# Splitting the final layer-norm output of token tile 6 into column halves interleaved with the last Vector-engine steps

A Trainium2 kernel in raw Bass, reviewed for correctness before it was run.

## The reference

~~~python
import math
import jax, jax.numpy as jnp
from jax import lax
import numpy as np
D_MODEL = 1024
BATCH = 1
SEQ = 512
DEPTH = 1
DEC_BATCH = 1
DEC_SEQ = 1024
PAST_LEN = 128
HEAD_DIM = 64
N_HEADS = D_MODEL // HEAD_DIM
A_HEADS = N_HEADS // 2
A_KV_HEADS = 2
A_GROUP = A_HEADS // A_KV_HEADS
A_RADIUS = 128
B_HEADS = N_HEADS - A_HEADS
B_DILATIONS = ((128, 1), (512, 4), (2048, 16))
A_WIDTH = A_HEADS * HEAD_DIM
A_KV_WIDTH = A_KV_HEADS * HEAD_DIM
B_WIDTH = B_HEADS * HEAD_DIM
MIX_WIDTH = A_WIDTH + B_WIDTH
IN_WIDTH = A_WIDTH + 2 * A_KV_WIDTH + 3 * B_WIDTH
N_EXPERTS = 16
N_GROUPS = 4
EXPERTS_PER_GROUP = N_EXPERTS // N_GROUPS
TOP_K = 2
D_EXPERT = 256
D_SHARED = 256
DEEPNORM_ALPHA = (2 * DEPTH) ** 0.25
DEEPNORM_BETA = (8 * DEPTH) ** -0.25
LN_EPS = 1e-5
RMS_EPS = 1e-6
kernel_name = "hybrid_bidir_window_dilated_moe_encoder"
def alibi_slopes():
    h = jnp.arange(1, N_HEADS + 1, dtype=jnp.float32)
    return jnp.exp2(-8.0 * h / N_HEADS)
def layer_norm(x, g, b):
    xf = x.astype(jnp.float32)
    mu = xf.mean(-1, keepdims=True)
    var = jnp.square(xf - mu).mean(-1, keepdims=True)
    return ((xf - mu) * lax.rsqrt(var + LN_EPS) * g.astype(jnp.float32) + b.astype(jnp.float32)).astype(x.dtype)
def rms_norm(x, g):
    xf = x.astype(jnp.float32)
    ms = jnp.square(xf).mean(-1, keepdims=True)
    return (xf * lax.rsqrt(ms + RMS_EPS) * g.astype(jnp.float32)).astype(x.dtype)
def banded_attention(q, k, v, radius, slopes, dist_scale, sink=None):
    bsz, L, G, R, hd = q.shape
    blk = radius
    nb = -(-L // blk)
    Lp = nb * blk
    qb = jnp.pad(q, ((0, 0), (0, Lp - L), (0, 0), (0, 0), (0, 0))).reshape(bsz, nb, blk, G, R, hd).astype(jnp.float32)
    padk = ((0, 0), (blk, Lp - L + blk), (0, 0), (0, 0))
    kp = jnp.pad(k, padk).reshape(bsz, nb + 2, blk, G, hd).astype(jnp.float32)
    vp = jnp.pad(v, padk).reshape(bsz, nb + 2, blk, G, hd).astype(jnp.float32)
    def band(t):
        return jnp.concatenate([t[:, :-2], t[:, 1:-1], t[:, 2:]], axis=2)
    kb, vb = band(kp), band(vp)
    s = jnp.einsum('bnqgrd,bnkgd->bngrqk', qb, kb) * (hd ** -0.5)
    qpos = jnp.arange(nb)[:, None] * blk + jnp.arange(blk)[None, :]
    kpos = (jnp.arange(nb)[:, None] - 1) * blk + jnp.arange(3 * blk)[None, :]
    rel = kpos[:, None, :] - qpos[:, :, None]
    valid = (jnp.abs(rel) <= radius) & (kpos[:, None, :] >= 0) & (kpos[:, None, :] < L)
    dist = jnp.abs(rel).astype(jnp.float32) * dist_scale
    s = s - slopes.astype(jnp.float32)[None, None, :, :, None, None] * dist[None, :, None, None]
    s = jnp.where(valid[None, :, None, None], s, -jnp.inf)
    m = s.max(-1)
    if sink is not None:
        sk = sink.astype(jnp.float32)[None, None, :, :, None]
        m = jnp.maximum(m, sk)
    p = jnp.exp(s - m[..., None])
    denom = p.sum(-1)
    if sink is not None:
        denom = denom + jnp.exp(sk - m)
    o = jnp.einsum('bngrqk,bnkgd->bnqgrd', p, vb) / jnp.transpose(denom, (0, 1, 4, 2, 3))[..., None]
    o = o.reshape(bsz, Lp, G, R, hd)[:, :L]
    lse = jnp.transpose(m + jnp.log(denom), (0, 1, 4, 2, 3)).reshape(bsz, Lp, G, R)[:, :L]
    return o, lse
def dilated_attention(q, k, v, slopes):
    bsz, L, H, hd = q.shape
    outs, lses = [], []
    for window, d in B_DILATIONS:
        Ld = L // d
        def strided(t):
            return t.reshape(bsz, Ld, d, H, hd).transpose(0, 2, 1, 3, 4).reshape(bsz * d, Ld, H, hd)
        o, lse = banded_attention(strided(q)[:, :, :, None], strided(k), strided(v),
                                  (window // 2) // d, slopes[:, None], float(d))
        outs.append(o.reshape(bsz, d, Ld, H, hd).transpose(0, 2, 1, 3, 4).reshape(bsz, L, H, hd))
        lses.append(lse.reshape(bsz, d, Ld, H).transpose(0, 2, 1, 3).reshape(bsz, L, H))
    w = jax.nn.softmax(jnp.stack(lses, 0), axis=0)
    return jnp.einsum('cblh,cblhd->blhd', w, jnp.stack(outs, 0))
def mixer(x, w_in, sink, norm_a, norm_b, w_out):
    bsz, L, _ = x.shape
    proj = x @ w_in
    cuts = [A_WIDTH, A_WIDTH + A_KV_WIDTH, A_WIDTH + 2 * A_KV_WIDTH,
            A_WIDTH + 2 * A_KV_WIDTH + B_WIDTH, A_WIDTH + 2 * A_KV_WIDTH + 2 * B_WIDTH]
    qa, ka, va, qb, kb, vb = jnp.split(proj, cuts, axis=-1)
    slopes = alibi_slopes()
    oa, _ = banded_attention(qa.reshape(bsz, L, A_KV_HEADS, A_GROUP, HEAD_DIM),
                             ka.reshape(bsz, L, A_KV_HEADS, HEAD_DIM),
                             va.reshape(bsz, L, A_KV_HEADS, HEAD_DIM),
                             A_RADIUS, slopes[0::2].reshape(A_KV_HEADS, A_GROUP), 1.0,
                             sink.reshape(A_KV_HEADS, A_GROUP))
    ob = dilated_attention(qb.reshape(bsz, L, B_HEADS, HEAD_DIM), kb.reshape(bsz, L, B_HEADS, HEAD_DIM),
                           vb.reshape(bsz, L, B_HEADS, HEAD_DIM), slopes[1::2])
    oa = rms_norm(oa.reshape(bsz, L, A_WIDTH).astype(x.dtype), norm_a)
    ob = rms_norm(ob.reshape(bsz, L, B_WIDTH).astype(x.dtype), norm_b)
    return jnp.concatenate([oa, ob], axis=-1) @ w_out
def moe(x, w_router, router_bias, w_gate, w_up, w_down, ws_gate, ws_up, ws_down):
    shp = x.shape
    xt = x.reshape(-1, shp[-1])
    scores = jax.nn.sigmoid((xt @ w_router).astype(jnp.float32))
    biased = scores + router_bias.astype(jnp.float32)
    group_score = lax.top_k(biased.reshape(-1, N_GROUPS, EXPERTS_PER_GROUP), TOP_K)[0].sum(-1)
    sel_group = jnp.argmax(group_score, axis=-1)
    in_group = (jnp.arange(N_EXPERTS) // EXPERTS_PER_GROUP)[None, :] == sel_group[:, None]
    _, idx = lax.top_k(jnp.where(in_group, biased, -jnp.inf), TOP_K)
    sel = jnp.take_along_axis(scores, idx, axis=-1)
    sel = sel / sel.sum(-1, keepdims=True)
    gates = (jax.nn.one_hot(idx, N_EXPERTS, dtype=jnp.float32) * sel[..., None]).sum(1)
    h = jax.nn.silu(jnp.einsum('nd,edf->nef', xt, w_gate)) * jnp.einsum('nd,edf->nef', xt, w_up)
    h = h * gates[..., None].astype(h.dtype)
    y = jnp.einsum('nef,efd->nd', h, w_down)
    shared = (jax.nn.silu(xt @ ws_gate) * (xt @ ws_up)) @ ws_down
    return (y + shared).reshape(shp)
def trunk(x, w_in, sink_a, norm_a, norm_b, w_out, ln1_g, ln1_b, w_router, router_bias,
          w_gate, w_up, w_down, ws_gate, ws_up, ws_down, ln2_g, ln2_b):
    for l in range(DEPTH):
        x = layer_norm(DEEPNORM_ALPHA * x + mixer(x, w_in[l], sink_a[l], norm_a[l], norm_b[l], w_out[l]),
                       ln1_g[l], ln1_b[l])
        x = layer_norm(DEEPNORM_ALPHA * x + moe(x, w_router, router_bias, w_gate[l], w_up[l], w_down[l],
                                                 ws_gate[l], ws_up[l], ws_down[l]),
                       ln2_g[l], ln2_b[l])
    return x
def setup_inputs(seed: int = 0) -> dict:
    key = jax.random.key(seed)
    ks = jax.random.split(key, 22)
    nrm = jax.random.normal
    f32 = jnp.float32
    col_scale = jnp.concatenate([
        jnp.ones((A_WIDTH + A_KV_WIDTH,), f32),
        jnp.full((A_KV_WIDTH,), DEEPNORM_BETA, f32),
        jnp.ones((2 * B_WIDTH,), f32),
        jnp.full((B_WIDTH,), DEEPNORM_BETA, f32)])
    return {
        "x_prompt": nrm(ks[0], (BATCH, SEQ, D_MODEL), f32),
        "x_sample": nrm(ks[1], (DEC_BATCH, DEC_SEQ, D_MODEL), f32),
        "w_in": nrm(ks[2], (DEPTH, D_MODEL, IN_WIDTH), f32) * D_MODEL ** -0.5 * col_scale,
        "sink_a": nrm(ks[3], (DEPTH, A_HEADS), f32),
        "norm_a": 1.0 + 0.02 * nrm(ks[4], (DEPTH, A_WIDTH), f32),
        "norm_b": 1.0 + 0.02 * nrm(ks[5], (DEPTH, B_WIDTH), f32),
        "w_out": nrm(ks[6], (DEPTH, MIX_WIDTH, D_MODEL), f32) * MIX_WIDTH ** -0.5 * DEEPNORM_BETA,
        "ln1_g": 1.0 + 0.02 * nrm(ks[7], (DEPTH, D_MODEL), f32),
        "ln1_b": 0.02 * nrm(ks[8], (DEPTH, D_MODEL), f32),
        "w_router": nrm(ks[9], (D_MODEL, N_EXPERTS), f32) * D_MODEL ** -0.5,
        "router_bias": 0.01 * nrm(ks[10], (N_EXPERTS,), f32),
        "w_gate": nrm(ks[11], (DEPTH, N_EXPERTS, D_MODEL, D_EXPERT), f32) * D_MODEL ** -0.5,
        "w_up": nrm(ks[12], (DEPTH, N_EXPERTS, D_MODEL, D_EXPERT), f32) * D_MODEL ** -0.5,
        "w_down": nrm(ks[13], (DEPTH, N_EXPERTS, D_EXPERT, D_MODEL), f32) * D_EXPERT ** -0.5 * DEEPNORM_BETA,
        "ws_gate": nrm(ks[14], (DEPTH, D_MODEL, D_SHARED), f32) * D_MODEL ** -0.5,
        "ws_up": nrm(ks[15], (DEPTH, D_MODEL, D_SHARED), f32) * D_MODEL ** -0.5,
        "ws_down": nrm(ks[16], (DEPTH, D_SHARED, D_MODEL), f32) * D_SHARED ** -0.5 * DEEPNORM_BETA,
        "ln2_g": 1.0 + 0.02 * nrm(ks[17], (DEPTH, D_MODEL), f32),
        "ln2_b": 0.02 * nrm(ks[18], (DEPTH, D_MODEL), f32),
    }
def reference(x_prompt, x_sample, w_in, sink_a, norm_a, norm_b, w_out, ln1_g, ln1_b, w_router, router_bias,
              w_gate, w_up, w_down, ws_gate, ws_up, ws_down, ln2_g, ln2_b):
    y_prompt = trunk(x_prompt, w_in, sink_a, norm_a, norm_b, w_out, ln1_g, ln1_b, w_router, router_bias,
                     w_gate, w_up, w_down, ws_gate, ws_up, ws_down, ln2_g, ln2_b)
    y_sample = trunk(x_sample, w_in, sink_a, norm_a, norm_b, w_out, ln1_g, ln1_b, w_router, router_bias,
                     w_gate, w_up, w_down, ws_gate, ws_up, ws_down, ln2_g, ln2_b)
    return (y_prompt, y_sample)
_drawn_inputs = setup_inputs
def setup_inputs(seed=0):
    import zlib
    import numpy as np
    out = dict(_drawn_inputs(seed))
    spreads = {}
    factors = {}
    for name, (base, spread) in spreads.items():
        noise = np.random.default_rng([zlib.crc32(name.encode()), seed]).standard_normal(out[name].shape)
        drawn = base * np.exp(spread * noise) if base else spread * noise
        out[name] = __import__('jax').numpy.asarray(drawn.astype(out[name].dtype))
    for name, factor in factors.items():
        out[name] = (out[name] * factor).astype(out[name].dtype)
    return out
~~~

## The kernel before

This version passed the check below.

Parts that the change does not touch are left out, as marked.

~~~python
import numpy as np
import concourse.bass as bass
from concourse import mybir
from contextlib import ExitStack
FP32 = mybir.dt.float32
FP32R = mybir.dt.float32r
I32 = mybir.dt.int32
U32 = mybir.dt.uint32
ALU = mybir.AluOpType
ACT = mybir.ActivationFunctionType
AX = mybir.AxisListType
P = 128
D = 1024
KD = D // P
SEQS = ((0, 512), (512, 1024))
TOKENS = 1536
TILES = TOKENS // P
HD = 64
PAIRS = 4
OW = HD + 2
NE = 16
NGRP = 4
DE = 256
ALPHA = 2.0 ** 0.25
LN_EPS = 1e-5
RMS_EPS = 1e-6
A_RADIUS = 128
B_RADIUS = 64
ST = 256
EARLY = 3
LATE = TOKENS // ST - EARLY
RT = 224
R1 = RT - P
SLOT_TILES = (2 * TOKENS + NE * (RT - 1)) // RT // 2 * 2 + 2
MIN_PAIRS = -(-2 * TOKENS // RT) // 2
STEPS = -(-TOKENS // RT)
STRIDE = 2048
COLS = SLOT_TILES * 2
THIRD = 2 * TILES // 3
QA0, KA0, VA0, QB0, KB0, VB0 = 0, 512, 640, 768, 1280, 1792
UNITS = 72
BLOCK = 8
GT = 512
PRE = 6
GROUPS = 9
LAST_GROUPS = 6
WO_TILES = (3, 4, 5, 7, 8, 9, 10, 11)
WO_SLOTS = 3
MERGES = (47, 55, 63)
SQUARES = (56, 64)
SCALED = (59, 67)
OT_UNIT, OT1_UNIT = 61, 70
OP_UNIT = 65
OP_UNITS = 7
WARM = range(35, 61)
WARM_BANK = 6
BIG = 3.0e38
# ... lines 58 to 86 left out
def encoder_layer(nc, x, w_in, sink, norm_a, norm_b, w_out, ln1_g, ln1_b, w_router, router_bias,
                  w_gate, w_up, w_down, ws_gate, ws_up, ws_down, ln2_g, ln2_b,
                  tab_a, tab_1, tab_2, const, out):
    vb_d = nc.dram_tensor("vb_scratch", (TOKENS, 512), FP32, kind="Internal").ap()
    vb1_d = nc.dram_tensor("vb1_scratch", (TOKENS, 512), FP32, kind="Internal").ap()
    o_d = nc.dram_tensor("o_scratch", (TOKENS, 3 * PAIRS * 2 * OW), FP32, kind="Internal").ap()
    x1_d = nc.dram_tensor("x1_scratch", (TOKENS, D), FP32, kind="Internal").ap()
    acc_d = nc.dram_tensor("acc_scratch", (TOKENS + 2 * P, D), FP32, kind="Internal").ap()
    wo_d = nc.dram_tensor("wo_scratch", (P, 2 * KD * D), FP32, kind="Internal").ap()
    ctx = ExitStack()
    with ctx:
        def isb(name, *shape):
            return ctx.enter_context(nc.sbuf_tensor(name, list(shape), I32))
# ... lines 100 to 114 left out
        keep = ctx.enter_context(nc.sbuf_tensor("keep", [P, 1089], FP32))
# ... lines 116 to 140 left out
        def split_pair(stack, name, words):
            return [stack.enter_context(nc.sbuf_tensor(name + part, [P, words], FP32R))
# ... lines 143 to 147 left out
        GU = KD * 2 * DE
        with ExitStack() as phase:
            xT_t = phase.enter_context(nc.sbuf_tensor("xT", [P, 2 * KD * TOKENS], FP32R))
            xT = xT_t[:].rearrange("p (g s k n) -> p g s k n", g=3, s=2, k=KD)
            with ExitStack() as part:
                Q4_t = part.enter_context(nc.sbuf_tensor("Q4", [P, 2 * GT], FP32R))
            Q4 = Q4_t[:].rearrange("p (s n) -> p s n", s=2)
            raw_w_t = phase.enter_context(nc.sbuf_tensor("raw_w", [P, D], FP32))
            w_q, w_k = (split_pair(phase, n, D) for n in ("w_q", "w_k"))
            Va_t = phase.enter_context(nc.sbuf_tensor("Va", [P, TILES * P], FP32))
            Va = Va_t[:].rearrange("p (t c) -> p t c", c=P)
            raw_w = raw_w_t[:].rearrange("p (k c) -> p k c", c=P)
            with ExitStack() as part:
                wv_hi, wv_lo = split_pair(part, "w_v", KD * 640)
                a_work = part.enter_context(nc.sbuf_tensor("a_work", [P, 3 * D + KD * 640 + D], FP32))
# ... lines 163 to 170 left out
            KA_t = phase.enter_context(nc.sbuf_tensor("KA", [P, 2 * TOKENS], FP32R))
            tA_t = phase.enter_context(nc.sbuf_tensor("tA", [P, 2 * 384], FP32))
            stage = split_pair(phase, "stage", GT)
            tB_t = phase.enter_context(nc.sbuf_tensor("tB", [P, 2 * 256 + 2 * 384], FP32))
            Q0_t = phase.enter_context(nc.sbuf_tensor("Q0", [P, 4 * GT], FP32R))
            KB_t = phase.enter_context(nc.sbuf_tensor("KB", [P, 2 * TOKENS], FP32R))
            Q1_t = phase.enter_context(nc.sbuf_tensor("Q1", [P, 4 * GT], FP32R))
            KA, KB = (t[:].rearrange("p (h n) -> p h n", h=2) for t in (KA_t, KB_t))
            Q = [t[:].rearrange("p (h s n) -> p h s n", h=2, s=2) for t in (Q0_t, Q1_t)]
# ... lines 180 to 183 left out
            b_work = phase.enter_context(nc.sbuf_tensor("b_work", [P, 7088], FP32))
# ... lines 185 to 191 left out
        with ExitStack() as phase:
            w_o_t = phase.enter_context(nc.sbuf_tensor("w_o", [P, 2 * KD * D], FP32R))
            w_o = w_o_t[:].rearrange("p (k s n) -> p k s n", s=2, n=D)
            oT_hi, oT_lo = split_pair(phase, "oT", 2 * D)
            xr_t = phase.enter_context(nc.sbuf_tensor("xr", [P, 2 * D], FP32))
            xr = xr_t[:].rearrange("p (s n) -> p s n", s=2)
            phase.enter_context(nc.sbuf_tensor("raw_d_space", [P, 2 * D], FP32))
            phase.enter_context(nc.sbuf_tensor("Q4_space", [P, 2 * GT], FP32))
            c_work = phase.enter_context(nc.sbuf_tensor("c_work", [P, 13824], FP32))
# ... lines 201 to 224 left out
        with ExitStack() as phase:
            phase.enter_context(nc.sbuf_tensor("xg2_space", [P, 8 * D], FP32))
            xg2 = split_pair(phase, "xgT2", KD * 2 * P)
        d_work = ctx.enter_context(nc.sbuf_tensor("d_work", [P, (TILES + 4) * D], FP32))
        take, _ = cut(d_work)
        base = take(TILES, D)
        xg = take(2, D)
        sg = take(2, 512)
        hx = take(2, 512)
        h_hi, h_lo = split_pair(ctx, "hT", 2 * 512)
        slab = ctx.enter_context(nc.sbuf_tensor("slab", [P, 2, D], FP32))
        wd_hi = ctx.enter_context(nc.sbuf_tensor("w_dn_hi", [P, 2 * D], FP32R))
        raw_d_t = ctx.enter_context(nc.sbuf_tensor("raw_d", [P, 2 * D], FP32))
        raw_d = raw_d_t[:].rearrange("p (k n) -> p k n", n=D)
        with ExitStack() as phase:
            oneA_t = phase.enter_context(nc.sbuf_tensor("oneA", [P, 2 * THIRD * P], FP32R))
            oneB_t = phase.enter_context(nc.sbuf_tensor("oneB", [P, 2 * THIRD * 3 * COLS], FP32R))
            gate_t = phase.enter_context(nc.sbuf_tensor("gate_hi", [P, 2 * TILES], FP32R))
            oneA = oneA_t[:].rearrange("p (b c a) -> p b c a", b=2, a=P)
            oneB = oneB_t[:].rearrange("p (b c v s) -> p b c v s", b=2, v=3, s=COLS)
            r_work = phase.enter_context(nc.sbuf_tensor(
# ... lines 246 to 277 left out
        wd_lo = ctx.enter_context(nc.sbuf_tensor("w_dn_lo", [P, 2 * D], FP32R))
        tail_t = ctx.enter_context(nc.sbuf_tensor("tail", [P, 512], FP32))
        raw_gu_t = ctx.enter_context(nc.sbuf_tensor("raw_gu", [P, GU], FP32))
# ... lines 281 to 286 left out
        take, _ = cut(raw_gu_t)
        ln2g = take(D)
        ln2b = take(D)
        zb = take(D)
        zjunk = take(D)
        zsum, minus_mean, mean_32, zvar, rstd2 = (tri[:, TILES * c:TILES * c + TILES] for c in range(5))
        zbst = tri[:, 64:76].rearrange("p (a b) -> p a b", b=6)
        zmv = tri[:, 80:80 + 2 * TILES].rearrange("p (t a) -> p t a", a=2)
        Z_ORDER = (0, 1, 2, 3, 4, 6, 7, 5, 8, 9, 10, 11)
        Z_BN, Z_ACT = Z_ORDER[0:1], Z_ORDER[1:]
        Z_PE = (8, 9, 10)
        Z_DVE = tuple(t for t in Z_ORDER if t not in Z_PE)
# ... lines 299 to 304 left out
        bank = [ctx.enter_context(nc.psum_tensor(f"bank{b}", [P, 512], FP32)) for b in range(8)]
        names = """ones_ready id_loaded c_loaded x_ld0 x_ld1 xt_half xs_half xts_half xt_made xts_ready
# ... lines 307 to 316 left out
            gathers_begun stores_begun g_first g_second g_ld late_ld
            gcol_ready ln2_loaded z_var z_bn z_eps z_rstd fin_ready out_st0
            b_split b_ready z_centred z_scales z_summed fin_act""".split()
        names += [f"rows_ld{t}" for t in range(TILES)]
        S = {n: ctx.enter_context(nc.semaphore(n)) for n in names}
        block = ctx.enter_context(nc.Block())
        kinds = []
        for g in range(3):
            s0, L = SEQS[g > 0]
            for half in range(2):
                hp = slice(HD * half, HD * half + HD)
                for t in range(4):
                    j = 4 * g + t - s0 // P
# ... lines 330 to 335 left out
        for g in range(3):
            s0, L = SEQS[g > 0]
            nb = L // P
            for half in range(2):
                hp = slice(HD * half, HD * half + HD)
                for t in range(4):
                    j = 4 * g + t - s0 // P
# ... lines 343 to 351 left out
            for half in range(2):
                hp = slice(HD * half, HD * half + HD)
                ks = KB[:, half, s0:s0 + L].rearrange("c (b r s) -> c r b s", r=4, s=16)
                for r in range(4):
# ... lines 356 to 360 left out
        BLOCKS = [(0, g) for g in range(3)] + [(k, g) for g in range(3) for k in (1, 2)]
        PROJ = [("q", 2, 0), ("q", 0, 1), ("k", 1, None), ("k", 2, None), ("q", 1, 0), ("q", 2, 1),
# ... lines 363 to 368 left out
        FIRST = [("k", 0), ("k", 1), ("k", 2), ("q", 0), ("q", 1), ("k", 0)]
# ... lines 370 to 375 left out
        HEAD = [(0, 0, 8, 0, 4), (2, 0, 3, 5, 7), (1, 0, 8, 8, 12), (2, 3, 8, 13, 18)]
        PLAN = proj_plan(HEAD + [(3, 0, 8, 19, 23), (4, 0, 8, 24, 29), (5, 0, 8, 31, 40), (6, 0, 8, 41, 51), (7, 0, 8, 52, 61),
                                 (8, 0, 8, 62, 71)])
        PLAN_LAST = proj_plan(HEAD + [(3, 0, 8, 19, 22), (4, 0, 8, 23, 28), (5, 0, 8, 30, 46)])
# ... lines 380 to 399 left out
        FIRST_BANK = [4, 6, 7, 6, 7, 6]
        QK_BEHIND = 5
        PROJ_BANK = [7, 7, 6, 7, 6, 7, 6, 7, 6]
        PROJ_BANK_LAST = PROJ_BANK
        @block.sync
        def _(sp):
# ... lines 406 to 463 left out
            def dup(n, what, g, slot, keys):
                wait("proj_ready", n + 1)
                cols = slice(GT * g, GT * g + GT)
                for half in range(2):
                    rows = slice(HD * half, HD * half + HD)
                    for part in range(2):
                        src = plain(stage[part][rows, :])
# ... lines 471 to 529 left out
            def wo_back(a, b):
                for n in range(a, b):
                    at = slice(D * n, D * n + D)
                    sp.dma_start(plain(w_o_t[:, at]), wo_d[:, at]).then_inc(S["wo_back1" if n >= 8 else "wo_back0"], 16)
            def pair(i, last):
# ... lines 535 to 620 left out
            def load_raw_gu(gate_w, up_w, half):
                k = slice(KD // 2 * half, KD // 2 * half + KD // 2)
                for w, f in ((gate_w, slice(0, DE)), (up_w, slice(DE, 2 * DE))):
                    sp.dma_start(raw_gu[:, k, f], w.rearrange("(k p) f -> p k f", p=P)[:, k, :])\
                      .then_inc(S["wg_ld1" if half else "wg_ld0"], 16)
# ... lines 626 to 658 left out
            for q in range(EARLY):
                sp.dma_start(base[:, 2 * q:2 * q + 2, :], x1_two[q]).then_inc(S["base_ld"], 16)
            for h in range(2):
                sp.wait_ge(S[f"x1_st{h}"], 16 * (TILES // 2))
            late = slice(EARLY * ST, TOKENS)
            sp.dma_start(acc_d[late].rearrange("(p a) d -> p (a d)", p=P),
                         x1_d[late].rearrange("(p a) d -> p (a d)", p=P)).then_inc(S["acc_copied"], 16)
# ... lines 666 to 699 left out
            wait("wg_lo", (more * 2 + 6) * KD)
            sp.dma_start(ln2g, ln2_g.partition_broadcast(P)).then_inc(S["ln2_loaded"], 16)
            sp.dma_start(ln2b, ln2_b.partition_broadcast(P)).then_inc(S["ln2_loaded"], 16)
            for half in range(2):
                wait("y_st0" if half == 0 else "y_st1", more * 32 + 64)
            acc_t = acc_d.rearrange("(t p) d -> t p d", p=P)
            for t in Z_ORDER:
                sp.dma_start(base[:, t, :], acc_t[t]).then_inc(S[f"rows_ld{t}"], 16)
            for n, t in enumerate(Z_DVE):
                sp.wait_ge(S["fin_ready"], n + 1)
                sp.dma_start(out_t[t], base[:, t, :]).then_inc(S["out_st0"], 16)
            sp.wait_ge(S["out_st0"], 16 * TILES)
        @block.tensor
        def _(pe):
# ... lines 714 to 792 left out
            KEYS = {0: (3, 0), 24: (4, 2), 40: (6, 2)}
            QUERIES = {0: (1, 5), 8: (2, 5), 16: (3, 5), 24: (4, 5), 40: (5, 5), 56: (6, 5)}
# ... lines 795 to 831 left out
            def proj_steps(g, i, last):
                for n, k in (PLAN_LAST if last else PLAN).get(g, []):
                    if k == 0:
                        pe.wait_ge(S["proj_ready"], GROUPS * i + (PRE + (1 if n == 1 else 0 if n == 2 else n - 1)))
                        if n in (1, 6, 7):
                            pe.wait_ge(S["wq_lo"], i * 6 + (8, 10, 12)[(1, 6, 7).index(n)])
                    what, group, slot = PROJ[n]
                    proj(w_q if what == "q" else w_k, group, k, (PROJ_BANK_LAST if last else PROJ_BANK)[n])
# ... lines 840 to 1096 left out
            def scaled_rows(n, t):
                pe.wait_ge(S["z_centred"], n + 1)
                pe.wait_ge(S["z_scales"], n + 1)
                for c in range(2):
                    last = nc.tensor.matmul(bank[2 * n + c][:], zdiag[:, n, :], base[:, t, 512 * c:512 * c + 512],
                                            start=False, stop=True)
                last.then_inc(S["z_summed"], 1)
# ... lines 1104 to 1110 left out
        def _(act):
# ... lines 1112 to 1138 left out
            def wo_high(k):
# ... lines 1140 to 1142 left out
                for c in range(2):
                    w = slice(512 * c, 512 * c + 512)
                    nc.scalar.activation(wo_s[k % WO_SLOTS][:, w].bitcast(FP32R), wo_raw[k % WO_SLOTS][:, w], ACT.Copy,
                                         scale=gains[:, k:k + 1]).then_inc(S["wo_hi"], 1)
# ... lines 1147 to 1162 left out
            for t in range(TILES):
# ... lines 1164 to 1170 left out
                if t in WO_TILES:
                    wo_high(WO_TILES.index(t))
            def proj_high(n, b, mod4):
                act.wait_ge(S["proj_made"], n + 1)
# ... lines 1175 to 1183 left out
            STAGE_FREE = [("dup_q", 2), ("dup_q", 3), ("dup_q", 4), ("dup_done", 5), ("dup_done", 6),
# ... lines 1185 to 1345 left out
            def store_early():
                for tile in range(EARLY):
                    for half in range(2):
                        act.wait_ge(S["y_read0" if half == 0 else "y_read1"], tile + 1)
                    act.dma_start(acc_two[tile], base[:, 2 * tile:2 * tile + 2, :]).then_inc(S["acc_st"], 16)
            def rows_hit(n):
                act.wait_ge(S["rq_ready"], 1)
# ... lines 1353 to 1360 left out
            def d_step(q, s, n):
# ... lines 1362 to 1380 left out
                if n == LATE0 + 1:
                    act.wait_ge(S["ln2_loaded"], 32)
                    copy(ident_r, ident)
                    copy(b_hi, ln2b).then_inc(S["b_split"], 1)
                if soon:
                    xg_high(q + 1, 0, n + 1)
# ... lines 1387 to 1423 left out
            def z_stats(t):
                c = slice(t, t + 1)
                act.wait_ge(S[f"rows_ld{t}"], acc_loaded(t))
                if t >= 2 * EARLY:
                    act.wait_ge(S["y_read0" if t % 2 == 0 else "y_read1"], more * 2 + (EARLY + 5 + t // 2 - EARLY))
                act.drain()
                if t >= 2 * EARLY:
                    nc.scalar.activation(zjunk[:, 0:2], zpart[:, t, :], ACT.Copy, scale=-1.0 / D, accum_out=minus_mean[:, c])
                    nc.scalar.activation(zjunk[:, 2:4], zpart[:, t, :], ACT.Copy, scale=-1.0 / D / 32,
                                         accum_out=mean_32[:, c])
                else:
                    nc.scalar.activation(zjunk, base[:, t, :], ACT.Copy, accum_out=zsum[:, c])
                    act.drain()
                    nc.scalar.activation(minus_mean[:, c], zsum[:, c], ACT.Copy, scale=-1.0 / D)
                    nc.scalar.activation(mean_32[:, c], zsum[:, c], ACT.Copy, scale=-1.0 / D / 32)
                act.drain()
                nc.scalar.activation(zjunk, base[:, t, :], ACT.Square, scale=1.0 / 32,
                                     bias=mean_32[:, c], accum_out=zvar[:, c]).then_inc(S["z_var"], 1)
            xg_high(0, 1, 0, bank[5:7])
            lg(TILES - 4)
# ... lines 1444 to 1457 left out
            def scales(n, t):
                act.wait_ge(S["z_rstd"], Z_ORDER.index(t) + 1)
                copy_scaled = nc.scalar.activation(zdiag[:, n, :], ident, ACT.Copy, scale=rstd2[:, t:t + 1])
                copy_scaled.then_inc(S["z_scales"], 1)
            def rows_out(n, t):
                act.wait_ge(S["z_summed"], n + 1)
                for c in range(2):
                    last = copy(base[:, t, 512 * c:512 * c + 512], bank[2 * n + c][:])
                last.then_inc(S["fin_act"], 1)
                act.wait_ge(S["fin_act"], n + 1)
                act.dma_start(out_t[t], base[:, t, :]).then_inc(S["out_st0"], 16)
            for t in (5, 8, 9):
                z_stats(t)
# ... lines 1471 to 1478 left out
        def _(dve):
            V = nc.vector
# ... lines 1481 to 1520 left out
            def wo_low(k):
                for c in range(2):
                    w = slice(512 * c, 512 * c + 512)
                    dve.wait_ge(S["wo_hi"], 2 * k + c + 1)
                    V.scalar_tensor_tensor(wo_raw[k % WO_SLOTS][:, w].bitcast(FP32R), wo_raw[k % WO_SLOTS][:, w], gains[:, k:k + 1],
                                           wo_s[k % WO_SLOTS][:, w], ALU.mult, ALU.subtract).then_inc(S["wo_lo"], 1)
            for t in range(2, TILES):
# ... lines 1528 to 1530 left out
                if t - 2 in WO_TILES:
                    wo_low(WO_TILES.index(t - 2))
            w_split(1, w_q)
            wo_low(KD - 2)
# ... lines 1535 to 1701 left out
            def gu_split(q, s, n, part=range(KD)):
                flat = raw_gu.rearrange("p k f -> p (k f)")
                w_hi, w_lo = w_gu[gu_slot(s, n)]
                for k in part:
                    w = slice(512 * k, 512 * k + 512)
                    dve.wait_ge(S["wg_hi"], (q - (EARLY - 1)) * KD + (k + 1))
                    V.tensor_tensor(w_lo[:, w], flat[:, w], plain(w_hi[:, w]), ALU.subtract)\
                     .then_inc(S["wg_lo"], 1)
            def dn_split(q, n):
                flat = raw_d.rearrange("p k n -> p (k n)")
                for c in range(4):
                    w = slice(512 * c, 512 * c + 512)
                    dve.wait_ge(S["wd_hi"], c + 1 if n == 0 else (q - (EARLY - 1)) * 4 + (c + 1))
                    V.tensor_tensor(wd_lo[:, w], flat[:, w], plain(wd_hi[:, w]), ALU.subtract)\
                     .then_inc(S["wd_lo"], 1)
            def add_shared(q, tile, half):
                dve.wait_ge(S["dx_made"], 2 * q + half + 1)
                if tile >= EARLY:
                    dve.wait_ge(S[f"rows_ld{2 * tile + half}"], acc_loaded(2 * tile + half))
                else:
                    dve.wait_ge(S["base_ld"], 16 * EARLY)
                for c in range(2):
                    b = base[:, 2 * tile + half, 512 * c:512 * c + 512]
                    sums = zpart[:, 2 * tile + half, c:c + 1] if tile >= EARLY else None
                    last = V.scalar_tensor_tensor(b, bank[4 + 2 * half + c][:], 1.0 / ALPHA, b, ALU.mult, ALU.add,
                                                  accum_out=sums)
                last.then_inc(S["y_read0" if half == 0 else "y_read1"], 1)
            def gated(q, s, n):
                dve.wait_ge(S["sg_ready"], q + 1)
                V.tensor_tensor(hidden(hx[:, s, :], n), hidden(sg[:, s, :], n), hidden(bank[1][:], n), ALU.mult)\
                 .then_inc(S["hx_made"], 1)
            def h_low(q, s, n):
                dve.wait_ge(S["h_hi"], q + 1)
                V.tensor_tensor(hidden(h_lo[:, s * 512:s * 512 + 512], n), hidden(hx[:, s, :], n),
                                hidden(plain(h_hi[:, s * 512:s * 512 + 512]), n), ALU.subtract).then_inc(S["h_lo"], 1)
            def d_step(q, s, n):
                last = n == LATE0 + LATE - 1
                soon = n in (0, EARLY, LATE0, LATE0 + 1)
                if n > LATE0 + 1:
                    add_shared(q - 2, EARLY + n - 2 - LATE0, 1)
                if EARLY <= n - 1 <= LATE0:
                    dn_split(q - 1, n - 1)
                if EARLY < n + 1 <= LATE0:
                    gu_split(q + 1, 1 - s, n + 1)
                if last:
                    for t in (2, 3, 4):
                        z_out(t)
                if n == LATE0 + 1:
                    dve.wait_ge(S["b_split"], 1)
                    V.tensor_tensor(b_lo, ln2b, plain(b_hi), ALU.subtract).then_inc(S["b_ready"], 1)
                if soon:
                    xg_low(q + 1, 0, n + 1)
                    if n == LATE0 + 1:
                        z_moments(Z_BN[0])
                    xg_low(q + 1, 1, n + 1)
                if n == LATE0 + 1:
                    z_out(0)
                gated(q, s, n)
                if n == LATE0 + 1:
                    z_out(1)
                if not last and not soon:
                    xg_low(q + 1, 0, n + 1)
                h_low(q, s, n)
                if not last and not soon:
                    xg_low(q + 1, 1, n + 1)
                if n > LATE0:
                    add_shared(q - 1, EARLY + n - 1 - LATE0, 0)
            def ranks(val, tmp, rk, start):
                n = val.shape[1] * val.shape[2] // 4
                v4, c4, r4_ = (a.rearrange("p t e -> p (t e)").rearrange("p (n f) -> p n f", f=4)
                               for a in (val, tmp, rk))
                V.tensor_copy(r4_, start.unsqueeze(1).to_broadcast([P, n, 4]))
                for d in range(1, 4):
                    dve.drain()
                    V.tensor_tensor(c4[:, :, 0:4 - d], v4[:, :, 0:4 - d], v4[:, :, d:4], ALU.is_ge)
                    dve.drain()
                    V.tensor_tensor(r4_[:, :, d:4], r4_[:, :, d:4], c4[:, :, 0:4 - d], ALU.add)
                    dve.drain()
                    V.tensor_tensor(r4_[:, :, 0:4 - d], r4_[:, :, 0:4 - d], c4[:, :, 0:4 - d], ALU.subtract)
                dve.drain()
            def flat(a):
                return a.rearrange("p t e -> p (t e)")
            def route_scores():
                dve.wait_ge(S["c_loaded"], 16)
                V.memset(msk[:, TILES, :], 0.0)
                V.tensor_copy(id2, token_id.unsqueeze(2).to_broadcast([P, TILES, 2]))
                V.tensor_scalar(steps, iota_j[:, 0:STEPS], float(RT), None, ALU.mult)
                dve.wait_ge(S["lgexp_done"], 1)
                V.tensor_scalar(flat(score), flat(score), 1.0, None, ALU.add)
                dve.drain()
                V.reciprocal(flat(score), flat(score))
                dve.drain()
                V.tensor_tensor(bia, score, rbias.unsqueeze(1).to_broadcast([P, TILES, NE]), ALU.add)
                dve.drain()
                ranks(bia, cmp_, rank, rank0)
            def route_groups():
                V.tensor_scalar(flat(rank), flat(rank), 1.5, None, ALU.is_lt)
                dve.drain()
                V.tensor_tensor(flat(cmp_), flat(rank), flat(bia), ALU.mult)
                dve.drain()
                V.tensor_reduce(flat(gsc), flat(cmp_).rearrange("p (n f) -> p n f", f=4), AX.X, ALU.add)
                dve.drain()
                ranks(gsc, gcmp, grank, rank0)
                V.scalar_tensor_tensor(flat(msk[:, 0:TILES, :]).rearrange("p (n f) -> p n f", f=4),
                                       flat(grank).unsqueeze(2).to_broadcast([P, TILES * NGRP, 4]), 0.5,
                                       flat(rank).rearrange("p (n f) -> p n f", f=4),
                                       ALU.is_lt, ALU.mult).then_inc(S["cum_need"], 1)
            def route_slots():
                dve.wait_ge(S["cum_made"], 1)
                V.tensor_tensor(cmpn, bank[7][:, TILES * NE:(TILES + 1) * NE].unsqueeze(2).to_broadcast([P, NE, STEPS]),
                                steps.unsqueeze(1).to_broadcast([P, NE, STEPS]), ALU.is_gt)
                V.tensor_copy(slot, bank[7][:, 0:TILES * NE].rearrange("p (t e) -> p t e", e=NE))\
# ... lines 1814 to 1857 left out
                dve.drain()
                V.tensor_scalar(rq_i[:, 0, :], flat(two_i[:]), P - 1, None, ALU.bitwise_and)
                V.tensor_scalar(rq_i[:, 1, :], flat(two_i[:]), 7, None, ALU.arith_shift_right)
                dve.drain()
                V.tensor_copy(flat(rq), flat(rq_i[:])).then_inc(S["rq_ready"], 1)
                V.tensor_tensor(gate, gate, den.unsqueeze(2).to_broadcast([P, TILES, 2]), ALU.mult)
                dve.drain()
                V.tensor_copy(gate_t[:], flat(gate))
                dve.drain()
                V.tensor_tensor(gate_lo, flat(gate), plain(gate_t[:]), ALU.subtract)
                dve.drain()
            def route_experts():
                V.tensor_tensor(cmpj, iota_j[:, 0:SLOT_TILES].unsqueeze(2).to_broadcast([P, SLOT_TILES, NE]),
                                tend.unsqueeze(1).to_broadcast([P, SLOT_TILES, NE]), ALU.is_ge)
                V.tensor_scalar(more_i[:, 0:1], tend[:, NE - 1:NE], -3.0, None, ALU.add)
                dve.drain()
                V.tensor_reduce(ej, cmpj, AX.X, ALU.add)
                V.tensor_scalar(more_i[:, 0:1], more_i[:, 0:1], 1, None, ALU.arith_shift_right)
                dve.drain()
                V.tensor_scalar(ej_i[:], ej, float(NE - 1), None, ALU.min).then_inc(S["ej_ready"], 1)
                for h in range(2):
                    V.tensor_scalar(free_row[:, h::2], ones[:, 0:COLS // 2], row_p, float(P * h), ALU.mult, ALU.add)
                dve.drain()
            def route_tables(n):
                c = slice(THIRD * n, THIRD * n + THIRD)
                if n == 2:
                    dve.wait_ge(S["idm_made"], 1)
                b = oneB[:, n % 2]
                V.tensor_tensor(hit, rq[:, 1, c].unsqueeze(2).to_broadcast([P, THIRD, COLS]),
                                iota_j.unsqueeze(1).to_broadcast([P, THIRD, COLS]), ALU.is_equal)
                dve.drain()
                for v, by in enumerate((flat(id2)[:, c], plain(gate_t[:])[:, c], gate_lo[:, c])):
                    last = V.tensor_tensor(b[:, :, v, :], hit, by.unsqueeze(2).to_broadcast([P, THIRD, COLS]), ALU.mult)
                last.then_inc(S["id_need"], 1)
                dve.drain()
            def route_done():
                dve.wait_ge(S["idm_made"], 3)
                ids = bank[2][:, 0:COLS]
                V.tensor_scalar(idtab[:], ids, float(TOKENS), float(TOKENS - 1), ALU.add, ALU.min)\
                 .then_inc(S["id_ready"], 1)
                V.tensor_copy(gtab, bank[2][:, COLS:2 * COLS])
                V.scalar_tensor_tensor(spare, ids, 0.0, free_row, ALU.is_equal, ALU.mult)
                dve.drain()
                V.tensor_tensor(gtab, gtab, bank[2][:, 2 * COLS:3 * COLS], ALU.add)
                V.scalar_tensor_tensor(dsttab[:], ids, float(TOKENS), spare, ALU.add, ALU.add)\
                 .then_inc(S["table_ready"], 1)
            def z_moments(t):
                dve.wait_ge(S[f"rows_ld{t}"], acc_loaded(t))
                for c in range(2):
                    V.bn_stats(zbst[:, c, :], base[:, t, 512 * c:512 * c + 512])
                dve.drain()
                V.bn_aggr(zmv[:, t, :], zbst.rearrange("p a b -> p (a b)")).then_inc(S["z_bn"], 1)
                dve.drain()
            def z_out(t):
                if t == Z_ORDER[0]:
                    dve.wait_ge(S["ln2_loaded"], 32)
                dve.wait_ge(S["z_rstd"], Z_ORDER.index(t) + 1)
                dve.drain()
                if t in Z_BN:
                    V.scalar_tensor_tensor(zb, base[:, t, :], zmv[:, t, 0:1], ln2g, ALU.subtract, ALU.mult)
                else:
                    V.scalar_tensor_tensor(zb, base[:, t, :], minus_mean[:, t:t + 1], ln2g, ALU.add, ALU.mult)
                dve.drain()
                V.scalar_tensor_tensor(base[:, t, :], zb, rstd2[:, t:t + 1], ln2b, ALU.mult, ALU.add)\
                 .then_inc(S["fin_ready"], 1)
            xg_low(0, 1, 0, bank[5:7])
            residual(TILES - 1, 1, 16 * (TILES // 2))
            ln1_stats(TILES - 1, 1)
            ln1_apply(TILES - 1, 1, 16 * (TILES // 2 - 1))
            dve.drain()
            dn_split(0, 0)
            xg_low(1, 0, 1)
            xg_low(1, 1, 1)
            route_scores()
            gated(0, 0, 0)
            route_groups()
            xg_low(2, 0, 2)
            xg_low(2, 1, 2, bank[5:7])
            h_low(0, 0, 0)
            route_slots()
            gated(1, 1, 1)
            route_tables(0)
            route_experts()
            route_tables(1)
            route_tables(2)
            h_low(1, 1, 1)
            add_shared(0, 0, 0)
            route_done()
            gated(2, 0, 2)
            add_shared(0, 0, 1)
            h_low(2, 0, 2)
            add_shared(1, 1, 0)
            gu_split(EARLY, 1, EARLY, range(0, 4))
            add_shared(1, 1, 1)
            gu_split(EARLY, 1, EARLY, range(4, KD))
            xg_low(EARLY, 0, EARLY)
            xg_low(EARLY, 1, EARLY, bank[0:2])
            add_shared(2, 2, 0)
            add_shared(2, 2, 1)
            for q in range(EARLY, EARLY + 3):
                d_step(q, q % 2, q)
            more = dve.value_load(more_i[0:1, 0:1], min_val=MIN_PAIRS - 2, max_val=SLOT_TILES // 2 - 2)
            with dve.Fori(0, more) as i:
                d_step(2 * i + (EARLY + 3), 0, EARLY + 3)
                d_step(2 * i + (EARLY + 4), 1, EARLY + 4)
            d_step(more * 2 + (EARLY + 3), 0, EARLY + 5)
            for n in range(LATE):
                d_step(more * 2 + (EARLY + 4 + n), (n + 1) % 2, LATE0 + n)
            end = more * 2 + (EARLY + 4 + LATE - 1)
            add_shared(end - 1, EARLY + LATE - 2, 1)
            z_out(6)
            add_shared(end, EARLY + LATE - 1, 0)
            def z_centre(t):
                dve.wait_ge(S["z_var"], Z_ACT.index(t) + 1)
                V.scalar_tensor_tensor(base[:, t, :], base[:, t, :], minus_mean[:, t:t + 1], ln2g, ALU.add, ALU.mult)\
                 .then_inc(S["z_centred"], 1)
            z_centre(8)
            add_shared(end, EARLY + LATE - 1, 1)
            z_centre(9)
            z_centre(10)
            for t in (7, 5, 11):
                z_out(t)
        @block.gpsimd
        def _(pool):
            G = nc.gpsimd
            def rsqrt(dst, src, eps):
                G.tensor_tensor(dst, src, eps.to_broadcast([P, dst.shape[1]]), ALU.add)
                pool.drain()
                return G.tensor_tensor(dst, dst, minus_half.to_broadcast([P, dst.shape[1]]), ALU.pow)
            def c_step(t, s, ok, k=None):
                if ok(2):
                    pool.wait_ge(S["squares"], t + 3)
                    rsqrt(rms[:, s, :], ssq[:, s, :], eps_rms).then_inc(S["rms_rstd"], 1)
                if ok(-1):
                    pool.wait_ge(S["ln_var"], t)
                    rsqrt(rstd[:, 1 - s, :], mv[:, 1 - s, 1:2], eps_ln).then_inc(S["ln_rstd"], 1)
                if k is not None:
                    pool.wait_ge(S["wg_hi"], k + 1)
                    w = bass.ds(k * 512, 512)
                    G.tensor_tensor(gu1[1][:, w], raw_gu.rearrange("p k f -> p (k f)")[:, w],
                                    plain(gu1[0][:, w]), ALU.subtract).then_inc(S["wg_lo"], 1)
            def place_queries(i, g, last):
                slot, u = Q[(3 + g) % 2], i * UNITS + 24 + 16 * g
                for half in range(2):
                    pool.wait_ge(S["qk_made"], u + 4 * half + 4)
                    if half == 0 and g < 2:
                        pool.wait_ge(S["wq_lo"], 2 * (3 * i + 4 + (0 if last else g + 1)))
                    if half == 1:
                        pool.wait_ge(S["q_placed"], 6 * i + 2 * g + 1)
                    for part in range(2):
                        to = (slot[:, 0] if half else Q4)[:, part, :]
                        end = G.tensor_copy(to.rearrange("c (r s) -> c r s", r=4),
                                            plain(slot[:, half, part, :]).rearrange("c (s r) -> c r s", r=4))
                    end.then_inc(S["q_placed"], 1)
            def load_wo(k):
                for c in range(2):
                    row = 256 * c + HD * k if k < 4 else P * k + HD * c
                    pool.dma_start(wo_raw[k % WO_SLOTS][HD * c:HD * c + HD, :], w_out[row:row + HD])\
                        .then_inc(S[f"wo_ld{k % WO_SLOTS}"], 16)
            pool.wait_ge(S["wv_made"], KD)
            for k in range(WO_SLOTS):
                load_wo(k)
            for k in range(KD):
                pool.wait_ge(S["wo_lo"], 2 * k + 2)
# ... lines 2022 to 2098 left out
            add_to_tokens(end)
            for n, t in enumerate(Z_ORDER):
                if t in Z_BN:
                    pool.wait_ge(S["z_bn"], Z_BN.index(t) + 1)
                else:
                    pool.wait_ge(S["z_var"], Z_ACT.index(t) + 1)
                var = zmv[:, t, 1:2] if t in Z_BN else zvar[:, t:t + 1]
                G.tensor_tensor(rstd2[:, t:t + 1], var, eps_z, ALU.add).then_inc(S["z_eps"], 1)
                pool.wait_ge(S["z_eps"], n + 1)
                G.tensor_tensor(rstd2[:, t:t + 1], rstd2[:, t:t + 1], minus_half, ALU.pow).then_inc(S["z_rstd"], 1)
_WEIGHTS = ["w_in", "sink_a", "norm_a", "norm_b", "w_out", "ln1_g", "ln1_b", "w_router", "router_bias",
            "w_gate", "w_up", "w_down", "ws_gate", "ws_up", "ws_down", "ln2_g", "ln2_b"]
_WHOLE = {"w_router", "router_bias"}
def kernel(**inputs):
# ... lines 2113 to 2116 left out
    def give(name, a):
        a = np.ascontiguousarray(a)
        arrays[f"in_{name}"] = a
        args.append(nc.dram_tensor(f"in_{name}", a.shape, mybir.dt.from_np(a.dtype), kind="ExternalInput").ap())
# ... lines 2121 to 2126 left out
    args.append(nc.dram_tensor("out_y", (TOKENS, D), FP32, kind="ExternalOutput").ap())
# ... lines 2128 to 2132 left out
~~~

## The change

The closing layer norm of tile 6 used to run as one `z_out(6)` late in the Vector engine's tail. The change splits it into two 512-column halves, each with a centre-and-gain step into `zb` and a scale-and-bias step back into `base`. The first centring half moves into the gap of the last `d_step` between `gated` and `h_low`, and the rest is spread around the remaining `add_shared` calls. The Vector engine should then wait less, and tile 6 should be ready for its store sooner.

~~~diff
--- before.py
+++ after.py
@@ -1756,8 +1756,10 @@
                     xg_low(q + 1, 1, n + 1)
                 if n == LATE0 + 1:
                     z_out(0)
                 gated(q, s, n)
+                if last:
+                    z_centre_half(6, 0)
                 if n == LATE0 + 1:
                     z_out(1)
                 if not last and not soon:
                     xg_low(q + 1, 0, n + 1)
@@ -1907,8 +1909,19 @@
                     V.bn_stats(zbst[:, c, :], base[:, t, 512 * c:512 * c + 512])
                 dve.drain()
                 V.bn_aggr(zmv[:, t, :], zbst.rearrange("p a b -> p (a b)")).then_inc(S["z_bn"], 1)
                 dve.drain()
+            def z_centre_half(t, c):
+                w = slice(512 * c, 512 * c + 512)
+                if c == 0:
+                    dve.wait_ge(S["z_var"], Z_ACT.index(t) + 1)
+                V.scalar_tensor_tensor(zb[:, w], base[:, t, w], minus_mean[:, t:t + 1], ln2g[:, w], ALU.add, ALU.mult)
+            def z_scale_half(t, c):
+                w = slice(512 * c, 512 * c + 512)
+                if c == 0:
+                    dve.wait_ge(S["z_rstd"], Z_ORDER.index(t) + 1)
+                dve.drain()
+                return V.scalar_tensor_tensor(base[:, t, w], zb[:, w], rstd2[:, t:t + 1], ln2b[:, w], ALU.mult, ALU.add)
             def z_out(t):
                 if t == Z_ORDER[0]:
                     dve.wait_ge(S["ln2_loaded"], 32)
                 dve.wait_ge(S["z_rstd"], Z_ORDER.index(t) + 1)
@@ -1963,10 +1976,12 @@
             d_step(more * 2 + (EARLY + 3), 0, EARLY + 5)
             for n in range(LATE):
                 d_step(more * 2 + (EARLY + 4 + n), (n + 1) % 2, LATE0 + n)
             end = more * 2 + (EARLY + 4 + LATE - 1)
+            z_centre_half(6, 1)
+            z_scale_half(6, 0)
             add_shared(end - 1, EARLY + LATE - 2, 1)
-            z_out(6)
+            z_scale_half(6, 1).then_inc(S["fin_ready"], 1)
             add_shared(end, EARLY + LATE - 1, 0)
             def z_centre(t):
                 dve.wait_ge(S["z_var"], Z_ACT.index(t) + 1)
                 V.scalar_tensor_tensor(base[:, t, :], base[:, t, :], minus_mean[:, t:t + 1], ln2g, ALU.add, ALU.mult)\
~~~

## The check

The check is the build for the chip, then a run in the instruction-level simulator with its race detector on. The run must end, and the outputs must be finite and agree with the reference within bounds. The ways it can end:

A. it passes
B. a data race: two accesses to the same memory (SBUF, PSUM or DRAM) that nothing orders, a PSUM bank conflict among them
C. a semaphore race: a wait that different increments can meet, or an increment or clear that is not ordered with a wait and can change what the wait sees
D. deadlock or hang: instructions wait on each other for ever, whether the build finds the cycle, the simulator stops, or the run times out
E. NaN or inf turns up in an output or on the way
F. wrong values: finite, but they differ from the reference by more than the check allows
G. a read of memory that was never written or still holds another tile's data, or an access out of bounds
H. the build refuses the kernel: no space, an operand or instruction that the hardware rules do not allow, or a check of the builder such as low-precision accumulation
I. the chip stops the program with an error

## The review, before the run

**Order on the Vector engine.** In the last `d_step` (`n = LATE0 + 2`) the order is now:
- `add_shared(end-2, 3, 1)`, `z_out(2)`, `z_out(3)`, `z_out(4)`
- `gated(end)`, `z_centre_half(6, 0)`, `h_low(end)`, `add_shared(end-1, 4, 0)`

After the loop come `z_centre_half(6, 1)`, `z_scale_half(6, 0)`, `add_shared(end-1, 4, 1)` and `z_scale_half(6, 1)`.

**The scratch `zb` (least trusted).** `zb` is a single buffer shared by every `z_out`.
- The last instruction of `z_out(4)` reads all of `zb`: `V.scalar_tensor_tensor(base[:, t, :], zb, rstd2...)`.
- The old code put `dve.drain()` in front of every later write of `zb`, because `z_out` drains after its `z_rstd` wait.
- `z_centre_half(6, 0)` writes `zb[:, 0:512]` with no drain. Its body resembles `z_centre`, which, behind a `z_var` wait that already orders the earlier accesses to that tile of `base`, writes `base` in place and so needs none.
- `gated` lies between the two, but it touches other buffers and waits only on `sg_ready`.
- The remaining candidate is `dve.wait_ge(S["z_var"], 5)`, met by ScalarE's `z_stats(6)`. That function waits on `rows_ld6` and on `y_read0` at `more*2 + 8`, which the previous step's `add_shared` supplies. Neither follows `z_out(4)`.
- The wait would order the pair only if `z_stats(6)` sits behind ScalarE's wait for `hx_made(end)`. Those lines are hidden. The new call fills the gap before `h_hi`, which suggests `z_stats(6)` comes earlier.

The kernel treats such same-engine write-after-read pairs as needing order:
- `ranks` drains before rewriting `c4`.
- `route_tables` drains after its last read of `hit`.
- `place_queries` waits on its own `q_placed` before overwriting `slot[:, 0]`.

`z_stats` also gives its two small activations separate `zjunk` columns, so program order alone seems not to count. An in-order datapath would probably give right values here, so this is a race-detector risk and not a value risk.

**Second half of `zb`.** `z_centre_half(6, 1)` follows `h_low`, which waits `h_hi >= q + 1`. That depends on `hx_made(end)` from `gated`, issued after `z_out(4)`. This half is ordered.

**Reads after writes of `zb`.** Both `z_scale_half` calls drain first. `z_out(7)` drains before it reuses `zb`. Safe.

**`base[:, 6]`.**
- It is written by `add_shared(.., 3, 0)` one step earlier. That write reaches `z_centre_half` through `y_read0`, ScalarE and `z_var`.
- The overwrite in `z_scale_half` follows ScalarE's Square read through `z_var`, GpSimd and `z_rstd >= 6`. Safe.

**Index arithmetic.** `Z_ACT.index(6)` is 4, so the wait is `z_var >= 5`. `Z_ORDER.index(6)` is 5, so the wait is `z_rstd >= 6`. `minus_mean[:, 6]` is drained before the Square that raises `z_var`. Safe.

**`fin_ready`.** Tiles 0 to 4 give five increments and `z_scale_half(6, 1)` gives the sixth. SP expects tile 6 sixth in `Z_DVE`. The first half's write precedes that increment, with a drain between. Only one half increments, so the total stays nine.

**Deadlock.** The new `z_var` wait stands before `h_low(end)`. `z_stats(6)` needs only loaded rows and the earlier `y_read0`. If ScalarE's `h_hi(end)` comes first, `gated` has already supplied `hx_made`. The `z_rstd` chain on GpSimd needs no later Vector work. Closed, apart from the hidden ScalarE lines.

**PSUM.** The new operations touch no bank, and the bank reads in `add_shared` keep their order and their `dx_made` waits.

**Shapes, initialisation and numerics.** All slices are `[P, 512]`. `ln2g` and `ln2b` were awaited in `z_out(0)`. The arithmetic per element equals the non-BN branch of `z_out`, and tile 6 is not in `Z_BN`. The helpers are defined before the last `d_step` is called.

The one suspicion with no closing line is the undrained write of `zb[:, 0:512]`.

Chances: A 0.43, B 0.48, C 0.01, D 0.04, E 0.01, F 0.01, G 0.01, H 0.01, I 0.00.

Forecast: B

## The result

The version failed with a data race.

~~~text
RaceCondition: Single-core race (core 0)
WRITE(raw_gu) without proper synchronization with prior op READ(raw_gu) which is DVE instruction #1761, but this WRITE is only synchronized with DVE instructions through #1760.
Prior Instruction I-12126 : DVE TensorScalarPtr out=[dt.float32@d_work_set+4096:[[16384, 128], [1, 1024]]] in=[dt.float32@raw_gu_set+2048:[[4096, 128], [1, 1024]], dt.float32@keep_set+180:[[1089, 128], [1, 1]], dt.float32@raw_gu_set+1024:[[4096, 128], [1, 1024]]] op0=AluOpType.mult reverse0=False op1=AluOpType.add reverse1=False apply_transpose=False is_tensor_scalar_addr=False is_scalar_tensor_tensor=True is_tensor_tensor_scan=False negate_second_output=False  update:S[fin_ready]++1
Current Instruction I-12132 : DVE TensorScalarPtr wait:S[z_var]>=5 out=[dt.float32@raw_gu_set+2048:[[4096, 128], [1, 512]]] in=[dt.float32@d_work_set+6144:[[16384, 128], [1, 512]], dt.float32@keep_set+146:[[1089, 128], [1, 1]], dt.float32@raw_gu_set:[[4096, 128], [1, 512]]] op0=AluOpType.add reverse0=False op1=AluOpType.mult reverse1=False apply_transpose=False is_tensor_scalar_addr=False is_scalar_tensor_tensor=True is_tensor_tensor_scan=False negate_second_output=False 
~~~

## The repair

A later version passed the same check. Against the failing version:

~~~diff
--- before.py
+++ after.py
@@ -1908,25 +1908,25 @@
                 for c in range(2):
                     V.bn_stats(zbst[:, c, :], base[:, t, 512 * c:512 * c + 512])
                 dve.drain()
                 V.bn_aggr(zmv[:, t, :], zbst.rearrange("p a b -> p (a b)")).then_inc(S["z_bn"], 1)
                 dve.drain()
             def z_centre_half(t, c):
                 w = slice(512 * c, 512 * c + 512)
                 if c == 0:
                     dve.wait_ge(S["z_var"], Z_ACT.index(t) + 1)
-                V.scalar_tensor_tensor(zb[:, w], base[:, t, w], minus_mean[:, t:t + 1], ln2g[:, w], ALU.add, ALU.mult)
+                V.scalar_tensor_tensor(base[:, t, w], base[:, t, w], minus_mean[:, t:t + 1], ln2g[:, w], ALU.add, ALU.mult)
             def z_scale_half(t, c):
                 w = slice(512 * c, 512 * c + 512)
                 if c == 0:
                     dve.wait_ge(S["z_rstd"], Z_ORDER.index(t) + 1)
                 dve.drain()
-                return V.scalar_tensor_tensor(base[:, t, w], zb[:, w], rstd2[:, t:t + 1], ln2b[:, w], ALU.mult, ALU.add)
+                return V.scalar_tensor_tensor(base[:, t, w], base[:, t, w], rstd2[:, t:t + 1], ln2b[:, w], ALU.mult, ALU.add)
             def z_out(t):
                 if t == Z_ORDER[0]:
                     dve.wait_ge(S["ln2_loaded"], 32)
                 dve.wait_ge(S["z_rstd"], Z_ORDER.index(t) + 1)
                 dve.drain()
                 if t in Z_BN:
                     V.scalar_tensor_tensor(zb, base[:, t, :], zmv[:, t, 0:1], ln2g, ALU.subtract, ALU.mult)
                 else:
                     V.scalar_tensor_tensor(zb, base[:, t, :], minus_mean[:, t:t + 1], ln2g, ALU.add, ALU.mult)
~~~

## Which parts matter

Each of these was run through the same check:

- only the part of the repair at lines 1917 to 1917 (from `V.scalar_tensor_tensor(zb[:, w], base[:, t, w], minus_mean[:, t:t + 1]`) of the failing version: gave wrong values ("output 0 (1, 512, 1024): relative error 9.971e-07 (under 2e-2 is asked for); farthest at (0, 261, 742): 1.4369618892669678 for 1.4369672536849976 / output 1 (1, 1024, 1024): relative error 4.978e-01 (under 2e-2 is asked for); farthest at (0, 279, 98): -2.8692708015441895 for 3.4017364978790283")
- only the part of the repair at lines 1923 to 1923 (from `return V.scalar_tensor_tensor(base[:, t, w], zb[:, w], rstd2[:, t:t + `) of the failing version: failed with a data race, as before

## Why

**The lines.** `zb` is one scratch tile inside `raw_gu`, shared by every `z_out`. The new helper writes it with `V.scalar_tensor_tensor(zb[:, w], base[:, t, w], minus_mean[:, t:t + 1], ln2g[:, w], ALU.add, ALU.mult)`. Nothing before that write orders it after the previous reader of `zb`.

**The two instructions.** `take` cuts `raw_gu` into `ln2g` at 0, `ln2b` at 1024, `zb` at 2048 and `zjunk` at 3072.
- The prior instruction writes `d_work_set+4096`, which is `base` tile 4 (4 × 1024). It reads `zb` at 2048 and `ln2b` at 1024 and raises `fin_ready`. That is the closing instruction of `z_out(4)`.
- The current instruction waits `S[z_var]>=5`, writes 512 columns at 2048, and reads `d_work_set+6144` (tile 6) and `ln2g`. That is `z_centre_half(6, 0)`, since `Z_ACT.index(6) + 1` is 5.

**The order of events.** In the last `d_step` the Vector engine issues `z_out(2)`, `z_out(3)`, `z_out(4)`, `gated`, then `z_centre_half(6, 0)`. The drain inside `z_out(4)` stands before its closing read of `zb`, so it covers only earlier instructions. This fits the message's "only synchronized with DVE instructions through #1760", with the unordered read being #1761.

After that read, `gated` waits only on `sg_ready`, which by the message does not reach the read, and the `z_var` wait brings no later Vector progress with it. The old `z_out(6)` reached `zb` only after its own `dve.drain()`, and that drain was lost in the split.

**The repair.** It centres tile 6 in place in `base` and scales it from `base`.
- The first changed line (1917) takes the racing write off `zb`. Run alone, the program reached the comparison of outputs, so the race was gone.
- The second changed line (1923) keeps the values right. Without it, `z_scale_half` still reads `zb`, which then holds what `z_out(4)` left. Tile 6 becomes tile 4's centred rows scaled by tile 6's `rstd2`.
- The reported worst place fits: row 279 of output 1 is token 791, which lies in tile 6 (768 to 895). Output 0, which holds tiles 0 to 3, agreed to 9.971e-07.
- The second line alone leaves the undrained write, and the run fails with the same race.

Both lines are therefore needed: the first for the race, the second for the result.

**Cure or silence.** It is a cure, because the shared buffer leaves the path. The in-place write has its order already. `add_shared` for tile 3, half 0 writes `base[:, 6]` and raises `y_read0`; `z_stats(6)` waits for that, reads the tile, and its Square raises `z_var`. The centring waits for `z_var`, and `z_scale_half` drains before it reads. `z_centre` already used this in-place form.

The `z_var` and `z_rstd` counts and the single `fin_ready` increment are unchanged by the repair and have no part in the fault. The position of the calls is unchanged too, but it matters: the first half stands before `h_low`, so the `h_hi` wait there cannot order it. A `dve.drain()` at the head of `z_centre_half` should also order the pair, at the cost of a drain (not run).

**Not settled.** The message reports one race, so no run shows whether `z_centre_half(6, 1)` would also have been reported in the failing version. The message does not name instruction #1760.

## On a chip

Probably only the checker objects. The Trainium skill's TensorE page gives the Vector engine's queue as strict FIFO, and its VectorE page reports measured stale data for a read that follows a write, not for a write that follows a read; here `gated` also runs between the two. No page or run shown measures this pair on a chip, so harm there is not settled.

## The review in hindsight

The forecast was right, and it named the exact pair: the closing read of `zb` in `z_out(4)` against the write of `zb[:, 0:512]` in `z_centre_half(6, 0)`.

The deciding step was to compare the new helper with what it replaced: "The old code put `dve.drain()` in front of every later write of `zb`". The review added that the model `z_centre` "writes `base` in place and so needs none". That contrast is also the repair.

It then tested the only waits that could have ordered the pair. `gated` waits on `sg_ready`. The `z_var` wait rests on `rows_ld6` and on a `y_read0` count from the step before, both older than `z_out(4)`. The message confirms that the order stopped one instruction short.

It also used drains and self-waits elsewhere in the kernel, such as those in `ranks` and `place_queries`, to judge that program order on one engine does not satisfy the check.

No real flaw shows. The odds of 0.48 against 0.43 left the matter close, because the lines that place `z_stats(6)` on ScalarE were left out.

## What to carry to other kernels

When a helper is split into pieces and moved, list the drains and waits of the original and check that before every write of a shared buffer, not only before every read, one of them orders the write after the buffer's last reader. A wait that merely stands there is not enough: the failing write had its `z_var` wait. A scratch tile shared by successive calls carries a write-after-read dependency on the same engine, and this race detector asks for a drain or a semaphore there even when an unrelated instruction runs between. Working in place on data that a semaphore already orders removes the dependency on the scratch tile (the in-place steps still need their own wait or explicit drain between write and read), but writer and reader must move together: one half of that repair alone gave wrong values, and the other half left the race.
